# A change to a kernel

A Trainium2 kernel in Tile for eight cores. Each change is traced through the code before it is run; then its result is given, and at the end why.

## The reference

~~~python
import math
import jax, jax.numpy as jnp
from jax import lax
import numpy as np
D_MODEL = 1024
BATCH = 1
SEQ = 1024
DEPTH = 1
CHUNK = 64
HEAD_DIM = 64
N_HEADS_FOX = 8
N_HEADS_CHUNK = 8
WIDTH_FOX = N_HEADS_FOX * HEAD_DIM
WIDTH_CHUNK = N_HEADS_CHUNK * HEAD_DIM
LEFT_CHUNKS = 8
BAND_CHUNKS = LEFT_CHUNKS + 1
REL_CLIP = 128
Q_BLOCK = 128
D_FF = 2816
CONV_WIDTH = 3
LN_EPS = 1e-5
N_MOD = 6
PROJ_SIZES = (WIDTH_FOX, WIDTH_FOX, WIDTH_FOX, N_HEADS_FOX,
              WIDTH_CHUNK, WIDTH_CHUNK, WIDTH_CHUNK, D_MODEL, D_MODEL)
PROJ_COLS = sum(PROJ_SIZES)
kernel_name = "fox_chunkattn_gated_hybrid_deepnorm_adaln"
def _layer_norm(x, gain=None, bias=None):
    xf = x.astype(jnp.float32)
    mu = jnp.mean(xf, axis=-1, keepdims=True)
    var = jnp.mean(jnp.square(xf - mu), axis=-1, keepdims=True)
    y = (xf - mu) * lax.rsqrt(var + LN_EPS)
    if gain is not None:
        y = y * gain.astype(jnp.float32) + bias.astype(jnp.float32)
    return y.astype(x.dtype)
def _forgetting_attention(q, k, v, f_logit):
    b, s, h, dh = q.shape
    n_blk = s // Q_BLOCK
    log_f = jax.nn.log_sigmoid(f_logit.astype(jnp.float32))
    cum = jnp.cumsum(log_f, axis=1).transpose(0, 2, 1)
    scale = 1.0 / math.sqrt(dh)
    k_pos = jnp.arange(s)
    q_blocks = q.reshape(b, n_blk, Q_BLOCK, h, dh).transpose(1, 0, 2, 3, 4)
    cum_blocks = cum.reshape(b, h, n_blk, Q_BLOCK).transpose(2, 0, 1, 3)
    neg = jnp.finfo(jnp.float32).min
    def block(args):
        qb, cq, i = args
        q_pos = i * Q_BLOCK + jnp.arange(Q_BLOCK)
        logits = jnp.einsum('bqhd,bkhd->bhqk', qb, k).astype(jnp.float32) * scale
        logits = logits + cq[:, :, :, None] - cum[:, :, None, :]
        mask = k_pos[None, :] <= q_pos[:, None]
        logits = jnp.where(mask[None, None], logits, neg)
        p = jax.nn.softmax(logits, axis=-1).astype(v.dtype)
        return jnp.einsum('bhqk,bkhd->bqhd', p, v)
    out = lax.map(block, (q_blocks, cum_blocks, jnp.arange(n_blk)))
    return out.transpose(1, 0, 2, 3, 4).reshape(b, s, h * dh)
def _chunk_band_attention(q, k, v, rel_table):
    b, s, h, dh = q.shape
    n_c = s // CHUNK
    band = BAND_CHUNKS * CHUNK
    qc = q.reshape(b, n_c, CHUNK, h, dh)
    pad = ((0, 0), (LEFT_CHUNKS, 0), (0, 0), (0, 0), (0, 0))
    kp = jnp.pad(k.reshape(b, n_c, CHUNK, h, dh), pad)
    vp = jnp.pad(v.reshape(b, n_c, CHUNK, h, dh), pad)
    band_idx = jnp.arange(n_c)[:, None] + jnp.arange(BAND_CHUNKS)[None, :]
    kb = kp[:, band_idx].reshape(b, n_c, band, h, dh)
    vb = vp[:, band_idx].reshape(b, n_c, band, h, dh)
    valid = jnp.repeat(band_idx >= LEFT_CHUNKS, CHUNK, axis=1)
    q_off = LEFT_CHUNKS * CHUNK + np.arange(CHUNK)
    rel = np.clip(q_off[:, None] - np.arange(band)[None, :], -REL_CLIP, REL_CLIP) + REL_CLIP
    bias = rel_table[:, rel].astype(jnp.float32)
    scale = 1.0 / math.sqrt(dh)
    logits = jnp.einsum('bcqhd,bckhd->bchqk', qc, kb).astype(jnp.float32) * scale
    logits = logits + bias[None, None]
    logits = jnp.where(valid[None, :, None, None, :], logits, jnp.finfo(jnp.float32).min)
    p = jax.nn.softmax(logits, axis=-1).astype(v.dtype)
    out = jnp.einsum('bchqk,bckhd->bcqhd', p, vb)
    return out.reshape(b, s, h * dh)
def _causal_depthwise_conv(u, w, bias):
    s = u.shape[1]
    up = jnp.pad(u, ((0, 0), (CONV_WIDTH - 1, 0), (0, 0)))
    y = bias
    for j in range(CONV_WIDTH):
        y = y + w[j] * up[:, j:j + s]
    return y
def setup_float32(seed: int = 0) -> dict:
    key = jax.random.key(0)
    ks = jax.random.split(key, 20)
    beta = (8.0 * DEPTH) ** -0.25
    f32 = jnp.float32
    nrm = lambda k, shape: jax.random.normal(k, shape, f32)
    col_scale = np.concatenate([
        np.ones(2 * WIDTH_FOX), beta * np.ones(WIDTH_FOX), 0.5 * np.ones(N_HEADS_FOX),
        np.ones(2 * WIDTH_CHUNK), beta * np.ones(WIDTH_CHUNK), np.ones(2 * D_MODEL)]).astype(np.float32)
    w_in = nrm(ks[2], (DEPTH, D_MODEL, PROJ_COLS)) * (D_MODEL ** -0.5) * jnp.asarray(col_scale)
    b_f = jnp.linspace(1.0, 5.0, N_HEADS_FOX, dtype=f32)[None, :] + 0.1 * nrm(ks[3], (DEPTH, N_HEADS_FOX))
    rel_bias = 0.5 * nrm(ks[4], (DEPTH, N_HEADS_CHUNK, 2 * REL_CLIP + 1))
    w_br_fox = nrm(ks[5], (DEPTH, WIDTH_FOX, D_MODEL)) * WIDTH_FOX ** -0.5
    w_br_chunk = nrm(ks[6], (DEPTH, WIDTH_CHUNK, D_MODEL)) * WIDTH_CHUNK ** -0.5
    w_out = nrm(ks[7], (DEPTH, D_MODEL, D_MODEL)) * (D_MODEL ** -0.5) * beta
    w_up = nrm(ks[8], (DEPTH, D_MODEL, 2 * D_FF)) * D_MODEL ** -0.5
    conv_w = 0.3 * nrm(ks[9], (DEPTH, CONV_WIDTH, 2 * D_FF)) + jnp.array([0.0, 0.0, 1.0], f32)[None, :, None]
    conv_b = 0.01 * nrm(ks[10], (DEPTH, 2 * D_FF))
    w_down = nrm(ks[11], (DEPTH, D_FF, D_MODEL)) * (D_FF ** -0.5) * beta
    w_ada = 0.2 * nrm(ks[12], (DEPTH, D_MODEL, N_MOD * D_MODEL)) * D_MODEL ** -0.5
    b_ada = 0.01 * nrm(ks[13], (DEPTH, N_MOD * D_MODEL))
    ln1_g = 1.0 + 0.05 * nrm(ks[14], (DEPTH, D_MODEL))
    ln1_b = 0.01 * nrm(ks[15], (DEPTH, D_MODEL))
    ln2_g = 1.0 + 0.05 * nrm(ks[16], (DEPTH, D_MODEL))
    ln2_b = 0.01 * nrm(ks[17], (DEPTH, D_MODEL))
    x = nrm(ks[0], (BATCH, SEQ, D_MODEL))
    c = nrm(ks[1], (BATCH, D_MODEL))
    return {"x": x, "c": c, "w_in": w_in, "b_f": b_f, "rel_bias": rel_bias,
            "w_br_fox": w_br_fox, "w_br_chunk": w_br_chunk, "w_out": w_out,
            "w_up": w_up, "conv_w": conv_w, "conv_b": conv_b, "w_down": w_down,
            "w_ada": w_ada, "b_ada": b_ada, "ln1_g": ln1_g, "ln1_b": ln1_b,
            "ln2_g": ln2_g, "ln2_b": ln2_b}
def reference_float32(x, c, w_in, b_f, rel_bias, w_br_fox, w_br_chunk, w_out, w_up, conv_w,
              conv_b, w_down, w_ada, b_ada, ln1_g, ln1_b, ln2_g, ln2_b):
    alpha = (2.0 * DEPTH) ** 0.25
    b, s, _ = x.shape
    split_points = list(np.cumsum(PROJ_SIZES)[:-1])
    cond = jax.nn.silu(c)
    for l in range(DEPTH):
        mod = cond @ w_ada[l] + b_ada[l]
        sh1, sc1, g1, sh2, sc2, g2 = jnp.split(mod[:, None, :], N_MOD, axis=-1)
        h = _layer_norm(x) * (1.0 + sc1) + sh1
        proj = h @ w_in[l]
        q_a, k_a, v_a, f_a, q_c, k_c, v_c, gate_a, gate_c = jnp.split(proj, split_points, axis=-1)
        heads_a = lambda t: t.reshape(b, s, N_HEADS_FOX, HEAD_DIM)
        heads_c = lambda t: t.reshape(b, s, N_HEADS_CHUNK, HEAD_DIM)
        o_a = _forgetting_attention(heads_a(q_a), heads_a(k_a), heads_a(v_a), f_a + b_f[l])
        o_c = _chunk_band_attention(heads_c(q_c), heads_c(k_c), heads_c(v_c), rel_bias[l])
        merged = (jax.nn.sigmoid(gate_a) * (o_a @ w_br_fox[l])
                  + jax.nn.sigmoid(gate_c) * (o_c @ w_br_chunk[l]))
        mix = merged @ w_out[l]
        x = _layer_norm(alpha * x + (1.0 + g1) * mix, ln1_g[l], ln1_b[l])
        h = _layer_norm(x) * (1.0 + sc2) + sh2
        u = _causal_depthwise_conv(h @ w_up[l], conv_w[l], conv_b[l])
        a, val = jnp.split(u, 2, axis=-1)
        y = (jax.nn.silu(a) * val) @ w_down[l]
        x = _layer_norm(alpha * x + (1.0 + g2) * y, ln2_g[l], ln2_b[l])
    return x
_drawn_inputs = setup_float32
def setup_float32(seed=0):
    import zlib
    import numpy as np
    out = dict(_drawn_inputs(seed))
    spreads = {}
    factors = {'rel_bias': 6.987, 'conv_b': 8.0, 'b_ada': 6.538, 'ln1_b': 5.338, 'ln2_b': 5.76}
    for name, (base, spread) in spreads.items():
        noise = np.random.default_rng([zlib.crc32(name.encode()), seed]).standard_normal(out[name].shape)
        drawn = base * np.exp(spread * noise) if base else spread * noise
        out[name] = __import__('jax').numpy.asarray(drawn.astype(out[name].dtype))
    for name, factor in factors.items():
        out[name] = (out[name] * factor).astype(out[name].dtype)
    return out
def setup_inputs():
    return {k: jnp.asarray(v).astype(jnp.bfloat16) for k, v in setup_float32(0).items()}
def reference(**inputs):
    out = reference_float32(**{k: v.astype(jnp.float32) for k, v in inputs.items()})
    return jax.tree.map(lambda v: v.astype(jnp.bfloat16), out)
~~~

## The kernel

This version passes the check below. Lines that stand in the diff are not repeated here, as marked.

~~~python
import math
from contextlib import ExitStack
import concourse.bass as bass
import concourse.tile as tile
from concourse import mybir
from concourse.replica_groups import get_cc_xor_peer_info
BF = mybir.dt.bfloat16
F32 = mybir.dt.float32
AF = mybir.ActivationFunctionType
OP = mybir.AluOpType
AX = mybir.AxisListType
ET = mybir.EngineType
RG = [list(range(8))]
ALL = ("core_a", "core_b", "hbm")
ALPHA = 2.0 ** 0.25
EPS = 1e-5
NEG = -1.0e30
SYNC = mybir.DependencyInfo(mybir.DependencyClass.Sync, mybir.DependencyReason.DATA)
def input_shard_spec():
    return {
        "x": (None, ALL, None),
        "c": (None, ALL),
        "w_ada": (None, ALL, None),
        "rel_bias": (None, ALL, None),
        "b_f": (None, ALL),
    }
def kernel(tc, ins, outs):
    with ExitStack() as ctx:
        _body(tc, ins, outs, ctx)
def _body(tc, ins, outs, ctx):
    nc = tc.nc
    V, A, G, T, SP = nc.vector, nc.scalar, nc.gpsimd, nc.tensor, nc.sync
    pid = SP.partition_id()
    w_in = ins["w_in"][0].rearrange("(k p) c -> p k c", p=128)
    w_up = ins["w_up"][0].rearrange("(k p) c -> p k c", p=128)
    ctx.enter_context(tc.manual_schedule(engines={ET.PE, ET.SP}))
    cst = ctx.enter_context(tc.sbuf_pool(name="cst", bufs=1))
    dr = ctx.enter_context(tc.tile_pool(name="dr", bufs=1, space=bass.MemoryType.DRAM))
    wk = ctx.enter_context(tc.sbuf_pool(name="wk", bufs=2))
    def tl(shape, dt, name):
        return cst.tile(shape, dt, name=name)
    def after(inst, dep, why="order"):
        tc.add_manual_dep(inst.ins, dep.ins.name, SYNC, reason=why)
    modE = tl([128, 8, 16], F32, "modE")
    modL = tl([128, 8, 32], F32, "modL")
# ... lines 46 to 56 stand in the diff
    A.dma_start(out=wada[:, 0:2048], in_=ins["w_ada"][0][:, 0:2048])
    bada = tl([48, 128], BF, "bada")
    A.dma_start(out=bada[:], in_=ins["b_ada"][0].rearrange("(j p) -> j p", p=128))
    W1 = tl([128, 8, 128], BF, "W1")
    W2 = tl([128, 8, 128], BF, "W2")
    W3 = tl([128, 8, 129], BF, "W3")
    WG = tl([128, 8, 2, 128], BF, "WG")
    SP.dma_start(out=W1[:, :, 0:64], in_=w_in[:, :, bass.ds(pid * 64, 64)])
# ... lines 65 to 70 stand in the diff
    T4 = tl([128, 128], BF, "T4")
    U = tl([128, 128], F32, "U")
    one32 = tl([128, 128], F32, "one32")
    onebf = tl([128, 128], BF, "onebf")
    half = tl([128, 1], F32, "half")
    def aff(t, cmp, base, fill, pat, cm):
        G.affine_select(out=t[:], in_=t[:], compare_op=cmp, fill=fill, base=base, pattern=pat, channel_multiplier=cm)
    V.memset(ident[:], 0.0)
    aff(ident, OP.not_equal, 0, 1.0, [[-1, 128]], 1)
    V.memset(half[:], -0.5)
    V.memset(J[:], 0.0)
    V.memset(Mst[:], 0.0)
    V.memset(T4[:], 0.0)
    V.memset(T4[0:64, 64:128], NEG)
# ... lines 85 to 99 stand in the diff
        for i, s in enumerate(srcs):
            V.bn_stats(st[:, i, :], s)
# ... lines 102 to 108 stand in the diff
        n = cc.remote_dma_broadcast_einops(out_ap, in_ap, remote_sem=s, **kw)
        cc.wait_inc(s, n, acquire=[out_ap])
    psctx = ExitStack()
# ... lines 112 to 117 stand in the diff
    th = wk.tile([128, 1], F32, name="th_c")
    A.activation(th[:], c_sb[:], AF.Tanh, scale=0.5)
# ... lines 120 to 213 stand in the diff
    mt = wk.tile([128, 16], F32, name="mtE")
    V.tensor_reduce(out=mt[:], in_=modE[:].rearrange("p r j -> p j r"), axis=AX.X, op=OP.add)
    V.tensor_tensor(out=mod[:, 0:16], in0=mt[:], in1=bT[:, 0:16], op=OP.add)
    h1T = tl([128, 8192], BF, "bigA").rearrange("p (k t) -> p k t", k=8)
    psq = [bank(i) for i in range(4)]
    for j in range(4):
        for kk in range(2):
            k = 2 * j + kk
            V.tensor_scalar(h1T[:, k, :].rearrange("p (r t) -> p r t", r=8), ev1[j][:, :, kk, :],
                            mod[:, 8 + k:9 + k], mod[:, k:k + 1], OP.mult, OP.add)
            for w, W in enumerate((W2, W1)):
                for hf in range(2):
                    T.matmul(psq[2 * w + hf][:], lhsT=W[:, k, :], rhs=h1T[:, k, hf * 512:(hf + 1) * 512],
                             start=k == 0, stop=k == 7)
    for w in range(2):
        QT, KT = ((QTc, KTn), (QTa, KTa))[w]
        for hf in range(2):
            s = slice(hf * 512, hf * 512 + 512)
            p = psq[2 * w + hf]
            A.mul(QT[0:64, s], p[0:64, :], 0.125)
# ... lines 234 to 241 stand in the diff
        for i in range(n):
            t = t0 + i
            for k in range(8):
                T.matmul(pv[:, i, :], lhsT=h1T[:, k, t * 128:(t + 1) * 128], rhs=W3[:, k, :],
                         start=k == 0, stop=k == 7)
# ... lines 247 to 257 stand in the diff
        fa = wk.tile([128, 8], F32, name="fa")
        V.scalar_tensor_tensor(fa[:], fl[:], -1.0, fl[:], OP.mult, OP.max)
        fe = wk.tile([128, 8], F32, name="fe")
        A.activation(fe[:], fa[:], AF.Exp, scale=-1.0)
        fn = wk.tile([128, 8], F32, name="fn")
        A.activation(fn[:], fe[:], AF.Ln, bias=1.0)
        ls = wk.tile([128, 8], F32, name="ls")
        V.scalar_tensor_tensor(ls[:], fl[:], 0.0, fn[:], OP.min, OP.subtract)
        return ls
    ls = cum_scalar()
    def cum_mm():
        pc = bank(6, (128, 8))
        T.matmul(pc[:], lhsT=U[:], rhs=ls[:], start=True, stop=False)
        for t in range(7):
            T.matmul(pc[:, t + 1:8], lhsT=one32[:], rhs=ls[:, t:t + 1].broadcast_to([128, 7 - t]),
                     start=False, stop=t == 6)
        ncum = wk.tile([128, 8], F32, name="ncum")
        V.tensor_scalar(ncum[:], pc[:], -1.0, None, OP.mult)
        V.tensor_copy(hml[:, :, 64], ncum[:])
        r1 = wk.tile([128, 8], F32, name="r1")
        V.tensor_tensor(out=r1[:], in0=ncum[:], in1=hml[:, :, 64], op=OP.subtract)
        V.tensor_copy(hml[:, :, 65], r1[:])
        V.tensor_tensor(out=hml[:, :, 66], in0=r1[:], in1=hml[:, :, 65], op=OP.subtract)
    def cum_rows():
        for hf in range(2):
            pr = bank(6)
# ... lines 284 to 290 stand in the diff
    g1b = tl([128, 1024], BF, "g1b")
    g2b = tl([128, 1024], BF, "g2b")
    cw = tl([128, 6, 4], F32, "cw")
    PJ = [(0, 128), (128, 128), (256, 96)]
    def gate_half(g, hf):
        box = {}
        def mm(k):
            if k == 0:
                box["p"] = bank(6)
            T.matmul(box["p"][:], lhsT=WG[:, k, g, :], rhs=h1T[:, k, hf * 512:(hf + 1) * 512], start=k == 0, stop=k == 7)
            if k == 7:
                A.activation(tg[:, g, hf * 512:(hf + 1) * 512], box["p"][:], AF.Tanh, scale=0.5)
                if g == 1 and hf == 1:
                    send(tgr[:], tg[:].rearrange("p g (s t) -> p g s t", s=8), rearrange="R p g S t -> S p R g t")
        return [lambda k=k: mm(k) for k in range(8)]
    def mod_late():
        mt2 = wk.tile([128, 32], F32, name="mtL")
        V.tensor_reduce(out=mt2[:], in_=modL[:].rearrange("p r j -> p j r"), axis=AX.X, op=OP.add)
        V.tensor_tensor(out=mod[:, 16:48], in0=mt2[:], in1=bT[:, 16:48], op=OP.add)
        V.tensor_scalar(mod[:, 32:40], mod[:, 32:40], 1.0, None, OP.add)
    def colscale(o, dst, hf):
        gs = wk.tile([128, 4], F32, name="gs")
        V.tensor_scalar(gs[:], mod[:, o + 4 * hf:o + 4 * hf + 4], 1.0, 0.5 / ALPHA, OP.add, OP.mult)
        pgb = bank(6)
        for i in range(4):
            dg = wk.tile([128, 128], BF, name="dg", bufs=4)
            V.tensor_scalar(dg[:], ident[:], gs[:, i:i + 1], None, OP.mult)
            T.matmul(pgb[:, i * 128:(i + 1) * 128], lhsT=onebf[:], rhs=dg[:], start=True, stop=True)
        A.copy(dst[:, hf * 512:(hf + 1) * 512], pgb[:])
        if dst is g1b:
            s = slice(hf * 512, hf * 512 + 512)
            for k in range(8):
                e = G if k % 2 else V
                e.tensor_tensor(out=wo[:, k, s], in0=wo[:, k, s], in1=g1b[:, s], op=OP.mult)
    def convw():
        pcw = bank(6, (128, 6, 4), BF)
        for h in range(2):
# ... lines 328 to 356 stand in the diff
        while fill and n > 0:
            w, f = fill.pop(0)
            f()
            n -= w
    items = [(1, i) for i in range(8)] + [(0, i) for i in range(8)]
    st = {}
    rot = [0]
    def s1(n):
        head, i = items[n]
        qs = slice(i * 128, (i + 1) * 128)
        kt0 = 0 if head == 0 else max(0, i - 4)
        nk = i + 1 - kt0
        mz = mzs[n % 4]
        parts = [(0, nk)] if nk <= 4 else [(0, 4), (4, nk)]
        mx = wk.tile([128, 2], F32, name="mx", bufs=4) if len(parts) == 2 else None
        for pi, (a, b) in enumerate(parts):
            pS = bank(rot[0] % 3)
# ... lines 374 to 380 stand in the diff
                for kt in range(kt0 + a, kt0 + b):
# ... lines 382 to 388 stand in the diff
                    elif dl == 4:
                        T.matmul(pS[:, cs], lhsT=T4[:], rhs=ident[:], start=False, stop=True)
            dst = mz[:, 96:97] if mx is None else mx[:, pi:pi + 1]
            V.tensor_reduce(out=dst, in_=pS[:, 0:(b - a) * 128], axis=AX.X, op=OP.max, negate=True)
        if mx is not None:
            V.tensor_tensor(out=mz[:, 96:97], in0=mx[:, 0:1], in1=mx[:, 1:2], op=OP.min)
    def s2(n):
        head, i = items[n]
        qs = slice(i * 128, (i + 1) * 128)
        pr = bank(7, (128, 128))
        T.matmul(pr[0:97, :], lhsT=mzs[n % 4][:], rhs=ident[:], start=True, stop=True)
        A.copy((QTc if head else QTa)[96:97, qs], pr[96:97, :])
    def s3(n):
        head, i = items[n]
        qs = slice(i * 128, (i + 1) * 128)
        kt0 = 0 if head == 0 else max(0, i - 4)
        nk = i + 1 - kt0
        P = atp.tile([128, 8, 128], BF, name="P", bufs=3)
        st[n] = P
        for c0 in range(0, nk, 4):
            c1 = min(nk, c0 + 4)
            st["t"] = st.get("t", 0) + 1
            pT = bank(3 + st["t"] % 2)
            for jj in range(c0, c1):
                kt = kt0 + jj
                dl = i - kt
# ... lines 415 to 426 stand in the diff
                        T.matmul(pT[:, cs], lhsT=ident[:], rhs=T4[:], start=False, stop=True)
            A.activation(P[:, c0:c1, :], pT[:, 0:(c1 - c0) * 128].rearrange("p (a b) -> p a b", b=128), AF.Exp)
    def s4(n):
        head, i = items[n]
        kt0 = 0 if head == 0 else max(0, i - 4)
# ... lines 432 to 450 stand in the diff
            s1(n)
        filler(2)
        if 0 <= n - 1 < N:
            s2(n - 1)
        if 0 <= n - 2 < N:
            s3(n - 2)
        filler(1 if n < N else 2)
        if 0 <= n - 3 < N:
            s4(n - 3)
    while fill:
        filler(1)
    atctx.close()
    ffp = ctx.enter_context(tc.sbuf_pool(name="ffp", bufs=1))
    x1 = tl([128, 1024], BF, "x1")
    mine2 = tl([128, 8, 128], BF, "mine1")
# ... lines 466 to 473 stand in the diff
        ma = wk.tile([128, 4, 128], BF, name="ma")
        gate2 = V.scalar_tensor_tensor(ma[:], tgr[:, c4, 0, :], 1.0, p[:], OP.add, OP.mult)
        V.tensor_tensor(out=mT[:, c4, :], in0=ma[:], in1=mcb[:, c4, :], op=OP.add)
        if hf == 0:
            wu = tl([128, 6144], BF, "bigB")[:, 0:5632].rearrange("p (k h c) -> p k h c", k=8, h=2)
            wd_src = ins["w_down"][0].rearrange("(r q) c -> q r c", q=352)
            wd = [None] * 3
            def load_wd(j):
                o, n = PJ[j]
                wd[j] = tl([128, 8192], BF, ("bigA", "wd1", "wd2")[j]).rearrange("p (k c) -> p k c", k=8)
                ds = []
                for q in range(4):
                    ds.append(SP.dma_start(out=wd[j][0:n, 2 * q:2 * q + 2, :], in_=wd_src[o:o + n, 2 * q:2 * q + 2, :]))
                return ds[0]
            for h in range(2):
                d = SP.dma_start(out=wu[:, :, h, :], in_=w_up[:, :, bass.ds(pid * 352 + h * 2816, 352)])
# ... lines 490 to 516 stand in the diff
    gate3 = None
    for h in range(2):
        pt2 = bank(4 + h, (128, 4, 128), BF)
        for k in range(4):
            T.transpose(out=pt2[:, k, :], in_=xn2[:, (4 * h + k) * 128:(4 * h + k + 1) * 128], identity=ident[:])
        for k in range(4):
            kk = 4 * h + k
            if k % 2 == 0:
                V.tensor_scalar(mine2[:, kk, :], pt2[:, k, :], mod[:, 32 + kk:33 + kk], mod[:, 24 + kk:25 + kk], OP.mult, OP.add)
            else:
                gate3 = A.activation(mine2[:, kk, :], pt2[:, k, :], AF.Identity, scale=mod[:, 32 + kk:33 + kk], bias=mod[:, 24 + kk:25 + kk])
# ... lines 528 to 533 stand in the diff
    for n in ("ln2_g", "ln2_b"):
        SP.dma_start(out=lng[n][:], in_=ins[n].broadcast_to([128, 1024]))
    psctx.close()
    ps5 = ctx.enter_context(tc.psum_pool(name="ps5", bufs=2))
    for j, (o, n) in enumerate(PJ):
        u = []
        pss = [ps5.tile([128, 1024], F32, name=f"pu{h}") for h in range(2)]
        def up(h, k, hf):
            T.matmul(pss[h][0:n, hf * 512:(hf + 1) * 512], lhsT=wu[:, k, h, o:o + n],
                     rhs=ev2[k // 2][:, hf * 4:hf * 4 + 4, k % 2, :],
                     start=k == 0, stop=k == 7)
        if j == 0:
            for k in range(8):
                for h in range(2):
                    for hf in range(2):
                        up(h, k, hf)
        else:
            for h in range(2):
                for hf in range(2):
                    for k in range(8):
                        up(h, k, hf)
        if n < 128:
            gT = ffp.tile([128, 1024], BF, name="gT", bufs=2)
            V.memset(gT[n:128, :], 0.0)
        else:
            gT = ffp.tile([128, 1024], BF, name="gT", bufs=2)
        for h in range(2):
            p = pss[h]
            cj = 3 * h + j
            t0 = ffp.tile([128, 1024], F32, name="t0", bufs=2)
            A.activation(t0[0:n, :], p[0:n, :], AF.Identity, scale=cw[0:n, cj, 2:3], bias=cw[0:n, cj, 3:4])
            V.scalar_tensor_tensor(t0[0:n, 1:1024], p[0:n, 0:1023], cw[0:n, cj, 1:2], t0[0:n, 1:1024], OP.mult, OP.add)
            ub = ffp.tile([128, 1024], BF, name=f"ub{h}", bufs=2)
            V.scalar_tensor_tensor(ub[0:n, 2:1024], p[0:n, 0:1022], cw[0:n, cj, 0:1], t0[0:n, 2:1024], OP.mult, OP.add)
            V.tensor_copy(ub[0:n, 0:2], t0[0:n, 0:2])
            u.append(ub)
        tha = ffp.tile([128, 1024], BF, name="tha", bufs=1)
        A.activation(tha[0:n, :], u[0][0:n, :], AF.Tanh, scale=0.5)
        sa = ffp.tile([128, 1024], BF, name="sa", bufs=1)
        V.scalar_tensor_tensor(sa[0:n, :], tha[0:n, :], 1.0, u[0][0:n, :], OP.add, OP.mult)
        V.tensor_tensor(out=gT[0:n, :], in0=sa[0:n, :], in1=u[1][0:n, :], op=OP.mult)
        send(gr[j][:], gT[:].rearrange("p (s t) -> p s t", s=8), rearrange="R p S t -> S p R t")
    xo = tl([128, 1024], BF, "xo")
    py = ps5.tile([128, 1024], F32, name="pu0")
    for j, (o, n) in enumerate(PJ):
        for r in range(8):
            for h in range(2):
                T.matmul(py[:, h * 512:(h + 1) * 512], lhsT=gr[j][0:n, r, :], rhs=wd[j][0:n, r, h * 512:(h + 1) * 512],
                         start=j == 0 and r == 0, stop=j == 2 and r == 7)
    z2 = ffp.tile([128, 1024], F32, name="t0", bufs=2)
    for h in range(2):
        s = slice(h * 512, (h + 1) * 512)
# ... lines 586 to 606 stand in the diff
~~~

## The check

Each version is built for the chip and then run in the instruction-level simulator with its race detector on. The run must end, and the outputs must be finite and agree with the reference within bounds. A version can fail by a data race, a semaphore race, a deadlock, NaN or inf, wrong values, a read of memory that it has not written, or a refusal by the build. The simulator fills memory that was never written with NaN and refuses most reads of bytes that still belong to an earlier tile. Tile gives a tile its slot at its first write; tiles of one tag take their slots in the order in which the code first writes them, while other ready work may be reordered; a deadlock over slots is found when the kernel is built.

## Change 1, to the kernel above

~~~diff
--- before.py
+++ after.py
@@ -46,11 +46,19 @@
     ev1 = [tl([128, 8, 2, 128], BF, f"ev1_{j}") for j in range(4)]
     ev2 = ev1
     tgr = tl([128, 8, 2, 128], BF, "tgr")
-    oTr = [tl([128, 8, 128], BF, f"oTr{h}") for h in range(2)]
+    oTr = [tl([128, 8, 64], BF, f"oTr{h}") for h in range(2)]
     gr = [tl([128, 8, 128], BF, f"gr{j}") for j in range(3)]
     shared = [modE, modL, tgr] + oTr + ev1 + gr
     x_sb = tl([128, 1024], BF, "x_sb")
     SP.dma_start(out=x_sb[:], in_=ins["x"][0])
+    H0 = tl([128, 128], BF, "H0")
+    H1 = tl([128, 128], BF, "H1")
+    crow = tl([65, 1], BF, "crow")
+    ext = dr.tile([256], BF, name="ext")
+    rel = ins["rel_bias"][0, 0]
+    erow = tl([1, 256], BF, "erow")
+    SP.dma_start(out=erow[:, 0:128], in_=ins["rel_bias"][0, :, 129:257])
+    SP.dma_start(out=crow[64:65, :], in_=ins["rel_bias"][0, :, 256:257])
     c_sb = tl([128, 1], BF, "c_sb")
     A.dma_start(out=c_sb[:], in_=ins["c"].rearrange("o p -> p o"))
     wada = tl([128, 6144], BF, "bigB")
@@ -65,6 +73,13 @@
     SP.dma_start(out=W1[:, :, 64:128], in_=w_in[:, :, bass.ds(pid * 64 + 512, 64)])
     SP.dma_start(out=W2[:, :, 0:64], in_=w_in[:, :, bass.ds(pid * 64 + 1544, 64)])
     SP.dma_start(out=W2[:, :, 64:128], in_=w_in[:, :, bass.ds(pid * 64 + 2056, 64)])
+    V.tensor_copy(erow[:, 128:256], erow[:, 127:128].broadcast_to([1, 128]))
+    SP.dma_start(out=ext[:].rearrange("(o f) -> o f", o=1), in_=erow[:])
+    SP.dma_start(out=H0[:], in_=bass.AP(rel.tensor, rel.offset + 1, [[1, 128], [1, 128]]))
+    bf_sb = tl([128, 1], BF, "bf_sb")
+    SP.dma_start(out=bf_sb[:], in_=ins["b_f"].broadcast_to([128, 1]))
+    extap = ext[:]
+    SP.dma_start(out=H1[:], in_=bass.AP(extap.tensor, extap.offset, [[1, 128], [1, 128]]))
     ident = tl([128, 128], BF, "ident")
     J = tl([128, 128], BF, "J")
     Mst = tl([128, 128], BF, "Mst")
@@ -85,15 +100,12 @@
     V.memset(U[:], 1.0)
     V.memset(one32[:], 1.0)
     V.memset(onebf[:], 1.0)
-    def rstd_of(mv, scale2, nm):
+    rs_i = [None]
+    def rstd_of(mv, eps, nm):
         ve = wk.tile([128, 1], F32, name="ve_" + nm)
-        V.tensor_scalar(ve[:], mv[:, 1:2], scale2, EPS, OP.mult, OP.add)
+        V.tensor_scalar(ve[:], mv[:, 1:2], eps, None, OP.add)
         rs = wk.tile([128, 1], F32, name="rs_" + nm)
-        G.tensor_tensor(out=rs[:], in0=ve[:], in1=half[:], op=OP.pow)
-        if scale2 != 1.0:
-            rs2 = wk.tile([128, 1], F32, name="rs2_" + nm)
-            V.tensor_scalar(rs2[:], rs[:], math.sqrt(scale2), None, OP.mult)
-            return rs2
+        rs_i[0] = G.tensor_tensor(out=rs[:], in0=ve[:], in1=half[:], op=OP.pow)
         return rs
     def stats(srcs, nm):
         st = wk.tile([128, len(srcs), 6], F32, name="st_" + nm)
@@ -102,7 +114,7 @@
         mv = wk.tile([128, 2], F32, name="mv_" + nm)
         V.bn_aggr(mv[:], st[:])
         return mv
-    cc = ctx.enter_context(tc.collective(replica_groups=RG, shared_outs=[t[:] for t in shared], sems=17))
+    cc = ctx.enter_context(tc.collective(replica_groups=RG, shared_outs=[t[:] for t in shared], sems=23))
     sems = list(cc.sems)
     def send(out_ap, in_ap, **kw):
         s = sems.pop(0)
@@ -112,6 +124,14 @@
     ps = psctx.enter_context(tc.psum_pool(name="ps", bufs=1))
     def bank(b, shape=(128, 512), dt=F32):
         return ps.tile(list(shape), dt, name=f"b{b}")
+    wz = tl([128, 512], BF, "wz")
+    V.memset(wz[:], 0.0)
+    def warm(n, dep=None, b=7):
+        w = bank(b)
+        for i in range(n):
+            m = T.matmul(w[:], lhsT=wz[:, 0:128], rhs=wz[:], start=True, stop=True)
+            if i == 0 and dep is not None:
+                after(m, dep)
     modm = tl([128, 48], F32, "modm")
     bT = tl([128, 48], F32, "bT")
     mod = tl([128, 48], F32, "mod")
@@ -120,94 +140,65 @@
     cond = tl([128, 1], BF, "cond")
     V.scalar_tensor_tensor(cond[:], th[:], 1.0, c_sb[:], OP.add, OP.mult)
     mv = stats([x_sb[:, 0:512], x_sb[:, 512:1024]], "x")
-    rs = rstd_of(mv, 1.0, "x")
+    rs = rstd_of(mv, EPS, "x")
     xn = tl([128, 1024], BF, "xn")
-    V.tensor_scalar(xn[:], x_sb[:], mv[:, 0:1], rs[:], OP.subtract, OP.mult)
     mine1 = tl([128, 8, 128], BF, "mine1")
-    pm = bank(6, (128, 48))
-    def modE_part():
-        for j in range(16):
-            T.matmul(pm[:, j:j + 1], lhsT=wada[:, j * 128:(j + 1) * 128], rhs=cond[:], start=True, stop=True)
-        A.mul(modm[:, 0:16], pm[:, 0:16], 0.5)
-        send(modE[:], modm[:, 0:16], repeat="R p j -> S p R j")
+    warm(14)
+    for h in range(2):
+        V.tensor_scalar(xn[:, h * 512:(h + 1) * 512], x_sb[:, h * 512:(h + 1) * 512], mv[:, 0:1], rs[:], OP.subtract, OP.mult)
     gate1 = None
-    for h in range(2):
-        pt = bank(4 + h, (128, 4, 128), BF)
-        for k in range(4):
-            T.transpose(out=pt[:, k, :], in_=xn[:, (4 * h + k) * 128:(4 * h + k + 1) * 128], identity=ident[:])
-        for q in range(2):
-            j = 2 * h + q
-            if q == 0:
-                V.tensor_copy(mine1[:, 2 * j:2 * j + 2, :], pt[:, 0:2, :])
-            else:
-                gate1 = A.copy(mine1[:, 2 * j:2 * j + 2, :], pt[:, 2:4, :])
-            send(ev1[j][:], mine1[:, 2 * j:2 * j + 2, :], repeat="R p k t -> S p R k t")
-        if h == 0:
-            modE_part()
-    d = SP.dma_start(out=W3[:, :, 0:64], in_=w_in[:, :, bass.ds(pid * 64 + 1024, 64)])
+    for j in range(4):
+        pt = bank(j, (128, 2, 128), BF)
+        for k in range(2):
+            T.transpose(out=pt[:, k, :], in_=xn[:, (2 * j + k) * 128:(2 * j + k + 1) * 128], identity=ident[:])
+        if j % 2 == 0:
+            V.tensor_copy(mine1[:, 2 * j:2 * j + 2, :], pt[:])
+        else:
+            gate1 = A.copy(mine1[:, 2 * j:2 * j + 2, :], pt[:])
+        send(ev1[j][:], mine1[:, 2 * j:2 * j + 2, :], repeat="R p k t -> S p R k t")
+        if j == 0:
+            pm = bank(6, (128, 48))
+            for i in range(16):
+                T.matmul(pm[:, i:i + 1], lhsT=wada[:, i * 128:(i + 1) * 128], rhs=cond[:], start=True, stop=True)
+            A.mul(modm[:, 0:16], pm[:, 0:16], 0.5)
+            send(modE[:], modm[:, 0:16], repeat="R p j -> S p R j")
+    warm(8)
+    d = SP.dma_start(out=wada[:, 2048:6144], in_=ins["w_ada"][0][:, 2048:6144])
     after(d, gate1)
+    SP.dma_start(out=W3[:, :, 0:64], in_=w_in[:, :, bass.ds(pid * 64 + 1024, 64)])
     SP.dma_start(out=W3[:, :, 64:128], in_=w_in[:, :, bass.ds(pid * 64 + 2568, 64)])
     SP.dma_start(out=W3[:, :, 128:129], in_=w_in[:, :, bass.ds(pid + 1536, 1)])
-    bf_sb = tl([128, 1], BF, "bf_sb")
-    SP.dma_start(out=bf_sb[:], in_=ins["b_f"].broadcast_to([128, 1]))
-    H0 = tl([128, 128], BF, "H0")
-    H1 = tl([128, 128], BF, "H1")
-    crow = tl([65, 1], BF, "crow")
-    ext = dr.tile([256], BF, name="ext")
-    rel = ins["rel_bias"][0, 0]
-    erow = tl([1, 256], BF, "erow")
-    SP.dma_start(out=erow[:, 0:128], in_=ins["rel_bias"][0, :, 129:257])
-    SP.dma_start(out=crow[64:65, :], in_=ins["rel_bias"][0, :, 256:257])
-    SP.dma_start(out=H0[:], in_=bass.AP(rel.tensor, rel.offset + 1, [[1, 128], [1, 128]]))
-    SP.dma_start(out=wada[:, 2048:6144], in_=ins["w_ada"][0][:, 2048:6144])
-    V.tensor_copy(erow[:, 128:256], erow[:, 127:128].broadcast_to([1, 128]))
-    SP.dma_start(out=ext[:].rearrange("(o f) -> o f", o=1), in_=erow[:])
     SP.dma_start(out=WG[:, :, 0, :], in_=w_in[:, :, bass.ds(pid * 128 + 3080, 128)])
-    extap = ext[:]
-    SP.dma_start(out=H1[:], in_=bass.AP(extap.tensor, extap.offset, [[1, 128], [1, 128]]))
     SP.dma_start(out=WG[:, :, 1, :], in_=w_in[:, :, bass.ds(pid * 128 + 4104, 128)])
-    cwr = tl([4, 2, 352], BF, "cwr")
-    for h in range(2):
-        SP.dma_start(out=cwr[0:3, h, :], in_=ins["conv_w"][0][:, bass.ds(pid * 352 + h * 2816, 352)])
-        SP.dma_start(out=cwr[3:4, h, :], in_=ins["conv_b"][:, bass.ds(pid * 352 + h * 2816, 352)])
-    wbr = [tl([128, 4, 1024], BF, f"wbr{h}") for h in range(2)]
-    wo = tl([128, 8, 1024], BF, "wo")
-    wo_src = ins["w_out"][0].rearrange("(k p) c -> p k c", p=128)
-    for q in range(4):
-        SP.dma_start(out=wo[:, 2 * q:2 * q + 2, :], in_=wo_src[:, 2 * q:2 * q + 2, :])
-    for h, n in ((1, "w_br_chunk"), (0, "w_br_fox")):
-        src = ins[n][0].rearrange("(k p) c -> p k c", p=128)
-        for q in range(2):
-            SP.dma_start(out=wbr[h][:, 2 * q:2 * q + 2, :], in_=src[:, 2 * q:2 * q + 2, :])
-    lng = {}
-    for n in ("ln1_g", "ln1_b", "ln2_g", "ln2_b"):
-        lng[n] = tl([128, 1024], BF, n)
-    for n in ("ln1_g", "ln1_b"):
-        SP.dma_start(out=lng[n][:], in_=ins[n].broadcast_to([128, 1024]))
     aff(J, OP.not_equal, -127, 1.0, [[1, 128]], 1)
     aff(Mst, OP.is_ge, 0, NEG, [[1, 128]], -1)
     aff(U, OP.is_ge, 0, 0.0, [[1, 128]], -1)
     atctx = ExitStack()
     atp = atctx.enter_context(tc.sbuf_pool(name="atp", bufs=1))
-    QTa = atp.tile([97, 1024], BF, name="QTa")
-    KTa = atp.tile([97, 1024], BF, name="KTa")
-    QTc = atp.tile([97, 1024], BF, name="QTc")
-    KTn = atp.tile([97, 1024], BF, name="KTn")
-    KTf = atp.tile([97, 1024], BF, name="KTf")
-    VA = [atp.tile([128, 8, 128], BF, name=f"V{h}") for h in range(2)]
+    QTa = atp.tile([128, 1024], BF, name="QTa")
+    KTa = atp.tile([128, 1024], BF, name="KTa")
+    QTc = atp.tile([128, 1024], BF, name="QTc")
+    KTn = atp.tile([128, 1024], BF, name="KTn")
+    KTf = atp.tile([128, 1024], BF, name="KTf")
+    VA = [atp.tile([128, 8, 65], BF, name=f"V{h}") for h in range(2)]
     hml = tl([128, 8, 67], BF, "hml")
     mzs = [tl([128, 97], BF, f"mz{i}") for i in range(4)]
-    for q in (QTc, QTa):
-        V.memset(q[64:96, :], 1.0)
+    ONE2 = 1.00195693969726562
+    def late_set(ap, val):
+        after(V.memset(ap, val), gate1)
+    for q, n in ((QTc, 65), (QTa, 67)):
+        late_set(q[64:128, :], 0.0)
+        late_set(q[64:n, :].bitcast(F32), ONE2)
     for k in (KTn, KTf, KTa):
-        V.memset(k[64:96, :], 0.0)
-        V.memset(k[96:97, :], 1.0)
+        late_set(k[64:128, :], 0.0)
+        late_set(k[96:97, :].bitcast(F32), ONE2)
     for v in VA:
-        V.memset(v[:, :, 64:128], 1.0)
-    V.memset(hml[:], 0.0)
+        late_set(v[:, :, 64:65], 1.0)
+    late_set(hml[:], 0.0)
     for m in mzs:
-        V.memset(m[:], 0.0)
-    pb = bank(7, (128, 48), BF)
+        late_set(m[:], 0.0)
+    late_set(H0[0:64, 0:64], NEG)
+    pb = bank(5, (128, 48), BF)
     T.transpose(out=pb[:], in_=bada[:], identity=ident[0:48, 0:48])
     V.tensor_copy(bT[:], pb[:])
     V.tensor_scalar(bT[:, 8:16], bT[:, 8:16], 1.0, None, OP.add)
@@ -234,8 +225,32 @@
             V.tensor_copy(KT[0:64, s], p[64:128, :])
             if w == 0:
                 V.tensor_copy(KTf[0:64, s], KTn[0:64, s])
-    V.memset(H0[0:64, 0:64], NEG)
     V.tensor_copy(KTf[64:65, :], crow[64:65, :].broadcast_to([1, 1024]))
+    pm2 = bank(6, (128, 32))
+    for j in range(16, 48):
+        T.matmul(pm2[:, j - 16:j - 15], lhsT=wada[:, j * 128:(j + 1) * 128], rhs=cond[:], start=True, stop=True)
+    gate0 = V.tensor_scalar(modm[:, 16:48], pm2[:], 0.5, None, OP.mult)
+    send(modL[:], modm[:, 16:48], repeat="R p j -> S p R j")
+    cwr = tl([4, 2, 352], BF, "cwr")
+    for h in range(2):
+        d = SP.dma_start(out=cwr[0:3, h, :], in_=ins["conv_w"][0][:, bass.ds(pid * 352 + h * 2816, 352)])
+        if h == 0:
+            after(d, gate0)
+        SP.dma_start(out=cwr[3:4, h, :], in_=ins["conv_b"][:, bass.ds(pid * 352 + h * 2816, 352)])
+    wbr = [tl([128, 4, 1024], BF, f"wbr{h}") for h in range(2)]
+    wo = tl([128, 8, 1024], BF, "wo")
+    wo_src = ins["w_out"][0].rearrange("(k p) c -> p k c", p=128)
+    for q in range(4):
+        SP.dma_start(out=wo[:, 2 * q:2 * q + 2, :], in_=wo_src[:, 2 * q:2 * q + 2, :])
+    for h, n in ((1, "w_br_chunk"), (0, "w_br_fox")):
+        src = ins[n][0].rearrange("(k p) c -> p k c", p=128)
+        for q in range(2):
+            SP.dma_start(out=wbr[h][:, 2 * q:2 * q + 2, :], in_=src[:, 2 * q:2 * q + 2, :])
+    lng = {}
+    for n in ("ln1_g", "ln1_b", "ln2_g", "ln2_b"):
+        lng[n] = tl([128, 1024], BF, n)
+    for n in ("ln1_g", "ln1_b"):
+        SP.dma_start(out=lng[n][:], in_=ins[n].broadcast_to([128, 1024]))
     fcol = tl([128, 8], F32, "fcol")
     for g, (t0, n) in enumerate(((0, 3), (3, 3), (6, 2))):
         pv = bank(4 + g % 2, (128, 3, 129))
@@ -247,11 +262,6 @@
         V.tensor_copy(fcol[:, t0:t0 + n], pv[:, 0:n, 128])
         V.tensor_copy(VA[1][:, t0:t0 + n, 0:64], pv[:, 0:n, 64:128])
         A.copy(VA[0][:, t0:t0 + n, 0:64], pv[:, 0:n, 0:64])
-    pm2 = bank(6, (128, 32))
-    for j in range(16, 48):
-        T.matmul(pm2[:, j - 16:j - 15], lhsT=wada[:, j * 128:(j + 1) * 128], rhs=cond[:], start=True, stop=True)
-    V.tensor_scalar(modm[:, 16:48], pm2[:], 0.5, None, OP.mult)
-    send(modL[:], modm[:, 16:48], repeat="R p j -> S p R j")
     def cum_scalar():
         fl = wk.tile([128, 8], F32, name="fl")
         V.tensor_scalar(fl[:], fcol[:], bf_sb[:], None, OP.add)
@@ -284,7 +294,7 @@
             for i in range(4):
                 T.matmul(pr[0:67, i * 128:(i + 1) * 128], lhsT=hml[:, hf * 4 + i, :], rhs=ident[:], start=True, stop=True)
             A.copy(KTa[64:67, hf * 512:(hf + 1) * 512], pr[64:67, :])
-    oT = [atp.tile([64, 1024], BF, name=f"oT{h}") for h in range(2)]
+    oT = [atp.tile([128, 8, 64], BF, name=f"oT{h}") for h in range(2)]
     tg = tl([128, 2, 1024], BF, "tg")
     mT = tl([128, 8, 128], BF, "mT")
     mcb = tl([128, 8, 128], BF, "mcb")
@@ -328,29 +338,32 @@
             for j, (o, n) in enumerate(PJ):
                 T.transpose(out=pcw[0:n, 3 * h + j, :], in_=cwr[:, h, o:o + n], identity=ident[0:4, 0:4])
                 V.tensor_copy(cw[0:n, 3 * h + j, :], pcw[0:n, 3 * h + j, :])
-    def pack(h):
-        V.tensor_copy(oTr[h][64:128, 0:8:2, :], oTr[h][0:64, 1:8:2, :])
+    oTk = [tl([128, 4, 128], BF, f"oTk{h}") for h in range(2)]
+    def pack(h, b):
+        p = bank(b, (128, 4, 128), BF)
+        for kt in range(4):
+            T.transpose(out=p[:, kt, :], in_=oTr[h][:, 2 * kt:2 * kt + 2, :].rearrange("p r d -> p (r d)"), identity=ident[:])
+        V.tensor_copy(oTk[h][:, 0:2, :], p[:, 0:2, :])
+        A.copy(oTk[h][:, 2:4, :], p[:, 2:4, :])
     def br_mm(h, hf, b):
         p = bank(b, (128, 4, 128))
         for ct in range(4):
             cs = slice((hf * 4 + ct) * 128, (hf * 4 + ct + 1) * 128)
             for kt in range(4):
-                T.matmul(p[:, ct, :], lhsT=wbr[h][:, kt, cs], rhs=oTr[h][:, 2 * kt, :], start=kt == 0, stop=kt == 3)
+                T.matmul(p[:, ct, :], lhsT=wbr[h][:, kt, cs], rhs=oTk[h][:, kt, :], start=kt == 0, stop=kt == 3)
         return p
     def br_chunk(hf):
         if hf == 0:
-            pack(1)
+            pack(1, 6)
         p = br_mm(1, hf, 6)
         c4 = slice(hf * 4, hf * 4 + 4)
         V.scalar_tensor_tensor(mcb[:, c4, :], tgr[:, c4, 1, :], 1.0, p[:], OP.add, OP.mult)
-    fill = []
-    fill += [(1, lambda: None)] * 4
-    fill += [(3, cum_mm), (3, cum_rows)]
-    for f in gate_half(0, 0) + gate_half(0, 1):
-        fill.append((1, f))
-    fill += [(1, mod_late), (2, lambda: colscale(16, g1b, 0)), (2, lambda: colscale(16, g1b, 1))]
-    for f in gate_half(1, 0) + gate_half(1, 1):
-        fill.append((1, f))
+    def gate_fill(g, hf):
+        return [(1, f) for f in gate_half(g, hf)]
+    fill = gate_fill(0, 0)
+    fill += [(2, cum_mm), (1, mod_late), (2, cum_rows)]
+    fill += [(2, lambda: colscale(16, g1b, 0)), (2, lambda: colscale(16, g1b, 1))]
+    fill += gate_fill(0, 1) + gate_fill(1, 0) + gate_fill(1, 1)
     fill += [(2, lambda: colscale(40, g2b, 0)), (2, lambda: colscale(40, g2b, 1)), (1, convw)]
     fill += [(4, lambda: br_chunk(0)), (4, lambda: br_chunk(1))]
     def filler(n):
@@ -374,7 +387,7 @@
             rot[0] += 1
             if head == 0:
                 last = b == nk
-                T.matmul(pS[:, 0:(b - a) * 128], lhsT=QTa[0:67, qs], rhs=KTa[0:67, a * 128:b * 128], start=True, stop=not last)
+                T.matmul(pS[:, 0:(b - a) * 128], lhsT=QTa[:, qs], rhs=KTa[:, a * 128:b * 128], start=True, stop=not last)
                 if last:
                     T.matmul(pS[:, (b - a - 1) * 128:(b - a) * 128], lhsT=Mst[:], rhs=ident[:], start=False, stop=True)
             else:
@@ -382,7 +395,7 @@
                     dl = i - kt
                     cs = slice((kt - kt0 - a) * 128, (kt - kt0 - a + 1) * 128)
                     KT = KTn if dl < 2 else KTf
-                    T.matmul(pS[:, cs], lhsT=QTc[0:65, qs], rhs=KT[0:65, kt * 128:(kt + 1) * 128],
+                    T.matmul(pS[:, cs], lhsT=QTc[:, qs], rhs=KT[:, kt * 128:(kt + 1) * 128],
                              start=True, stop=dl in (2, 3))
                     if dl < 2:
                         T.matmul(pS[:, cs], lhsT=(H0 if dl == 0 else H1)[:], rhs=J[:], start=False, stop=True)
@@ -415,12 +428,12 @@
                 cs = slice((jj - c0) * 128, (jj - c0 + 1) * 128)
                 ks = slice(kt * 128, (kt + 1) * 128)
                 if head == 0:
-                    T.matmul(pT[:, cs], lhsT=KTa[0:97, ks], rhs=QTa[0:97, qs], start=True, stop=dl != 0)
+                    T.matmul(pT[:, cs], lhsT=KTa[:, ks], rhs=QTa[:, qs], start=True, stop=dl != 0)
                     if dl == 0:
                         T.matmul(pT[:, cs], lhsT=ident[:], rhs=Mst[:], start=False, stop=True)
                 else:
                     KT = KTn if dl < 2 else KTf
-                    T.matmul(pT[:, cs], lhsT=KT[0:97, ks], rhs=QTc[0:97, qs], start=True, stop=dl in (2, 3))
+                    T.matmul(pT[:, cs], lhsT=KT[:, ks], rhs=QTc[:, qs], start=True, stop=dl in (2, 3))
                     if dl < 2:
                         T.matmul(pT[:, cs], lhsT=J[:], rhs=(H0 if dl == 0 else H1)[:], start=False, stop=True)
                     elif dl == 4:
@@ -432,19 +445,18 @@
         nk = i + 1 - kt0
         if i % 4 == 0:
             st["po"] = bank(5)
-        po = st["po"]
+        po = st["po"][:, 0:260].rearrange("p (t c) -> p t c", c=65)
         P = st[n]
         for jj in range(nk):
-            T.matmul(po[:, (i % 4) * 128:(i % 4 + 1) * 128], lhsT=VA[head][:, kt0 + jj, :], rhs=P[:, jj, :],
-                     start=jj == 0, stop=jj == nk - 1)
+            T.matmul(po[:, i % 4, :], lhsT=P[:, jj, :], rhs=VA[head][:, kt0 + jj, :], start=jj == 0, stop=jj == nk - 1)
         if i % 2 == 1:
-            ws = slice((i % 4 - 1) * 128, (i % 4 + 1) * 128)
-            hs = slice((i - 1) * 128, (i + 1) * 128)
-            rc = atp.tile([64, 256], F32, name="rc", bufs=2)
-            V.reciprocal(rc[:], po[64:128, ws])
-            V.tensor_tensor(out=oT[head][:, hs], in0=po[0:64, ws], in1=rc[:], op=OP.mult)
+            w = i % 4 - 1
+            rc = wk.tile([128, 2], F32, name="rc", bufs=2)
+            V.reciprocal(rc[:], po[:, w:w + 2, 64])
+            V.tensor_tensor(out=oT[head][:, i - 1:i + 1, :], in0=po[:, w:w + 2, 0:64],
+                            in1=rc[:].rearrange("p (t o) -> p t o", o=1).broadcast_to([128, 2, 64]), op=OP.mult)
         if i == 7:
-            send(oTr[head][0:64], oT[head][:].rearrange("p (s t) -> p s t", s=8), rearrange="R p S t -> S p R t")
+            send(oTr[head][:], oT[head][:], rearrange="R p S d -> S p R d")
     N = len(items)
     for n in range(N + 3):
         if n < N:
@@ -466,8 +478,8 @@
     pz = [bank(2), bank(3)]
     for h in range(2):
         T.matmul(pz[h][:], lhsT=ident[:], rhs=x_sb[:, h * 512:(h + 1) * 512], start=True, stop=False)
-    pack(0)
-    pas = []
+    warm(5)
+    pack(0, 4)
     for hf in range(2):
         p = br_mm(0, hf, hf)
         c4 = slice(hf * 4, hf * 4 + 4)
@@ -490,27 +502,33 @@
                 if h == 0:
                     after(d, gate2)
             load_wd(0)
-    for k in range(8):
-        for h in range(2):
+    for h in range(2):
+        for k in range(8):
             T.matmul(pz[h][:], lhsT=mT[:, k, :], rhs=wo[:, k, h * 512:(h + 1) * 512], start=False, stop=k == 7)
-    def layer(srcs, g, b, dst, nm):
+    def layer(srcs, g, b, dst, nm, hot=0):
         mv = stats(srcs, nm)
-        rs = rstd_of(mv, ALPHA * ALPHA, nm)
+        rs = rstd_of(mv, EPS / (ALPHA * ALPHA), nm)
         nb = wk.tile([128, 1], F32, name="nb_" + nm)
-        V.scalar_tensor_tensor(nb[:], mv[:, 0:1], -1.0, rs[:], OP.mult, OP.mult)
+        d = V.scalar_tensor_tensor(nb[:], mv[:, 0:1], -1.0, rs[:], OP.mult, OP.mult)
+        if hot:
+            warm(hot, d)
         for h in range(2):
             s = slice(h * 512, (h + 1) * 512)
             xa = wk.tile([128, 512], BF, name="xa_" + nm)
-            if h == 0:
+            if h == 1:
                 A.activation(xa[:], srcs[h], AF.Identity, scale=rs[:], bias=nb[:])
             else:
                 V.tensor_scalar(xa[:], srcs[h], mv[:, 0:1], rs[:], OP.subtract, OP.mult)
             V.tensor_tensor(out=xa[:], in0=xa[:], in1=lng[g][:, s], op=OP.mult)
-            V.tensor_tensor(out=dst[:, s], in0=xa[:], in1=lng[b][:, s], op=OP.add)
-    layer([pz[0][:], pz[1][:]], "ln1_g", "ln1_b", x1, "z1")
+            d = V.tensor_tensor(out=dst[:, s], in0=xa[:], in1=lng[b][:, s], op=OP.add)
+            if hot:
+                warm(hot, d)
+    warm(2)
+    layer([pz[0][:], pz[1][:]], "ln1_g", "ln1_b", x1, "z1", hot=4)
     mv = stats([x1[:, 0:512], x1[:, 512:1024]], "x1")
-    rs = rstd_of(mv, 1.0, "x1")
+    rs = rstd_of(mv, EPS, "x1")
     xn2 = tl([128, 1024], BF, "xn")
+    warm(4, rs_i[0])
     for h in range(2):
         s = slice(h * 512, (h + 1) * 512)
         V.tensor_scalar(xn2[:, s], x1[:, s], mv[:, 0:1], rs[:], OP.subtract, OP.mult)
@@ -528,6 +546,7 @@
             if kk % 2 == 1:
                 j = kk // 2
                 send(ev2[j][:], mine2[:, 2 * j:2 * j + 2, :], repeat="R p k t -> S p R k t")
+    warm(8)
     d = load_wd(1)
     after(d, gate3)
     load_wd(2)
@@ -586,21 +605,17 @@
         V.tensor_tensor(out=z2[:, s], in0=py[:, s], in1=g2b[:, s], op=OP.mult)
         V.tensor_tensor(out=z2[:, s], in0=z2[:, s], in1=x1[:, s], op=OP.add)
     layer([z2[:, 0:512], z2[:, 512:1024]], "ln2_g", "ln2_b", xo, "z2")
-    osem = sems.pop(0)
     outr = [ev1[r // 2][:].rearrange("p r k t -> p (r k t)")[:, (r % 2) * 1024:(r % 2 + 1) * 1024] for r in range(8)]
     oview = outs[0][0].rearrange("(r p) f -> p r f", p=128)
     for arm in tc.SwitchCoreId([ET.Pool, ET.SP]):
         r = arm.logical % 8
         if r:
             peer = get_cc_xor_peer_info(arm.logical, r, node_id_4=arm.node_id_4)
-            cc.remote_dma(outr[r], xo[:], remote_sem=osem, pid=peer.peer_pid,
+            cc.remote_dma(outr[r], xo[:], remote_sem=sems[r - 1], pid=peer.peer_pid,
                           routing_id=peer.peer_routing_id, dma_engine_mask=peer.peer_dma_mask)
         else:
             SP.dma_start(out=oview[:, 0, :], in_=xo[:])
-            total = 0
-            for q in range(1, 8):
+            for q in (1, 2, 3, 4, 5, 6, 7):
                 peer = get_cc_xor_peer_info(arm.logical ^ q, q, node_id_4=arm.node_id_4)
-                total += bin(peer.peer_dma_mask).count("1")
-            cc.wait_inc(osem, total, acquire=outr[1:])
-            for q in range(1, 8):
+                cc.wait_inc(sems[q - 1], bin(peer.peer_dma_mask).count("1"), acquire=[outr[q]])
                 SP.dma_start(out=oview[:, q, :], in_=outr[q])
~~~

### Trace

1. The hunks in order.
- `oTr` becomes [128, 8, 64]. H0, H1, crow, ext and erow, and their loads, move to the front of SP's order.
- The bias-table copy, ext store, H0/H1 loads and bf_sb follow the W1/W2 loads.
- `rstd_of` takes an eps. `sems=17` becomes 23.
- `wz` and `warm` are new, `warm` on bank 7.
- Transposes move to banks 0–3, with `modE` after j=0. The second `wada` load moves up, the weight loads move down.
- The attention operands grow to 128 rows. V tiles have 65 columns. `late_set` and `ONE2` replace the fills with 1.0.
- `pm2` and the modL send move before the V projection.
- `oT` becomes token-major. `pack` transposes into `oTk`. The fill order changes.
- s1 and s3 contract 128 rows. s4 swaps operands and uses 65 columns.
- The tail gains warm calls, `layer` a new eps, and the output seven semaphores.

2. Semaphores: do 23 suffice? The sends are ev1 4, modE 1, modL 1, oTr 2, tgr 1, ev2 4 and gr 3, which makes 16. The output uses `sems[r - 1]` for r = 1..7, the seven left. Sender and receiver both index by the xor distance, and each wait counts its own peer's mask. 16 + 7 = 23, so each wait has its own counter.

3. Early loads: can SP block itself? `V.tensor_copy(erow[:, 128:256], ...)` reads erow[127], which an SP load issued earlier writes. The store to `ext` waits for that copy, and the H1 load follows through Tile's tracking. H1 reads up to index 127 + 127 = 254 of 256. No edge runs backwards. The `H0[0:64, 0:64]` memset follows its load and comes before the first matmul that reads H0.

4. `rstd_of`: the old result was sqrt(s)·(s·var + eps)^-0.5 with s = ALPHA². The new one is (var + eps/s)^-0.5, which is equal. For x and x1, eps is EPS. Closed by algebra.

5. Warm matmuls: `wz` is memset before its first use, and [128, 512] fp32 fills exactly one 2 KiB bank. The tile named b7 is never read, and the later `pr` takes the slot after those writes. `warm(hot, d)` waits on a Vector instruction that depends on earlier PE work only. `warm(4, rs_i[0])` waits on the Pool instruction behind x1, also earlier. No cycle.

6. `wada`: columns 2048:6144 load after gate1, and pm2 reads j = 16..47, the same columns. The SP load `cwr` waits for gate0, which needs pm2, whose loads precede `cwr` on SP. That order closes.

7. Token-major output: for i=0, `lhsT=P[:, jj, :]` is [key, query] and `rhs=VA` is [key, 65], so po[:, 0, :] is [query, 65] with the sum in column 64, set to 1.0 by `late_set`. Four slots use 260 of 512 columns. Does a second `start` damage a neighbour? By the Trainium skill's PSUM page it clears bits over the bank and not data, and each slot's group is finished before the next opens. At i=7, w = 2 reads slots 2 and 3. After the send, oTr[p, R, d] holds this core's 128 tokens for head R. `pack` transposes two heads (128 columns) at a time, so oTk[kt] has rows 2kt·64 onward, the row order of wbr[:, kt]. Shapes and order agree.

8. 128-row contraction: are rows 65..127 defined? QTc and QTa get zeros on 64:128. The K tiles get zeros on 64:128 and then row 96. Projections write 0:64. During s1(n), row 96 of QT for that block is still zero, since s2(n) writes it later, so K's row 96 adds nothing. In s3 rows 64..66 and 96 contribute as before, provided their values are as before.

9. Those values: `late_set(q[64:n, :].bitcast(F32), ONE2)` views 1024 bf16 as 512 fp32 words. The word should hold two bf16 ones, 0x3F803F80. Its fraction is 0x3F80 = 16256, and 16256 / 8388608 = 0.0019378662. The constant is 1.00195693969726562. Its fraction times 8388608 splits as 0.001953125 → 16384 and 0.00000381469726562 → 32, total 16416 = 0x4020. So the word is 0x3F804020. The high half is 0x3F80 = 1.0. The low half is 0x4020: exponent 0x80, fraction 0x20, which is 2 × 1.25 = 2.5. The two halves differ.

10. Which elements hold 2.5? The Trainium skill does not say the byte order. The wide zero-memset form it gives is for zero only, so it does not cover this value. In either order one parity of columns gets 2.5; with low bytes first it is the even ones: columns 0, 512 and 1022 get 2.5, while 1, 513 and 1023 get 1.0.

11. Does a later line overwrite these rows? In QTc row 64 and QTa rows 64..66 nothing printed writes after the fill; `A.mul(QT[0:64, s], ...)` stops at 64 and s2 writes row 96 only. For K row 96, KTa's `cum_rows` writes 64:67 and KTf's crow copy writes row 64. KTn, KTf and KTa keep the mixed row at 96.

12. Effect in s3: the shift for key k is (−max)·KT[96, k]. Odd keys get −max, even keys −2.5·max. With max = 4, even keys carry an extra factor exp(−6), about 0.0025. This depends on the key, so the row sum does not cancel it, and the even keys nearly vanish from the softmax. In addition, even queries scale the forget term and the far-distance bias by 2.5; near blocks with KTn have row 64 zero, so near and far biases no longer match.

13. Finite or not? Query 0 in fox has one key: l − 2.5·l = −1.5·l, a moderate exponent. Elsewhere odd keys keep the exact shift, and max is usually non-negative, so even keys shrink. s1 and s3 use the same Q rows, so the max matches. The denominators stay positive and no overflow follows on normal data.

14. Forecast. Semaphores, SP order, PSUM groups and layouts close in steps 2 to 8. Step 9 is certain on every schedule: the constant for the packed ones decodes to 1.0 and 2.5, so both attention branches weigh about half their keys wrongly. The inputs scale rel_bias up by 6.987, so the error should be large in the output. The run should end with finite, wrong numbers.

Verdict before the run: it gives wrong values (chance of passing: 4 in 100).

### Result

The version gave wrong values.

~~~text
AssertionError: relative error 1.029017e-01 > 2e-2
assert 0.1029016561266337 < 0.02
~~~

## Trying a fix

Step 9 found this fault. The finite relative error 1.029017e-01 against 2e-2 fits `ONE2`, whose word 0x3F804020 packs 1.0 with 2.5. Both bf16 halves must be 0x3F80, so the fraction must be 16256 / 8388608; correcting the constant mends all five fills at once.

~~~diff
--- before.py
+++ after.py
@@ -184,5 +184,5 @@
     hml = tl([128, 8, 67], BF, "hml")
     mzs = [tl([128, 97], BF, f"mz{i}") for i in range(4)]
-    ONE2 = 1.00195693969726562
+    ONE2 = 1.0019378662109375
     def late_set(ap, val):
         after(V.memset(ap, val), gate1)
~~~

The new constant is 1 + 127/65536, exactly representable in fp32 as 0x3F803F80, so every packed element becomes 1.0 in either byte order. The shift on K row 96 is then equal for all keys, and the query rows scale nothing. No instruction, tile or semaphore changes, so no new race or space risk arises. The remaining risk is a smaller numerical fault in the new output layout that the large error hid. Chance of passing: 93 in 100.

The patched version passed the check.

The pass confirms that the unequal halves of `ONE2` were the fault and that no other one hidden behind it fails this check. It does not prove any single hunk of the change, none of which was run alone, and the patched version was not run on a chip. The patch cures the fault: the packed fills, the 128-row contractions and the rest of the change stay, and no order is added. The five fills share the one constant, so no other place needs mending.

## Why change 1 failed

The deciding rule is the encoding in the code: an fp32 fill through `bitcast(F32)` writes its 32-bit pattern over two bf16 elements, and each takes its own half. The kernel before the change filled these rows with 1.0 by `V.memset` in bf16, so no bit pattern had to be right. A chip would be harmed too, since its matmuls would read the same wrong operands (not run).

The trace in hindsight. Step 9 decided it, and the passing run of the patched version, which changes only that constant, confirms it.

Step 5 is false in saying that `warm(hot, d)` waits on an instruction "that depends on earlier PE work only". Inside `layer`, `nb` reads `rs`, which the Pool `pow` writes, and the final add reads `lng`, loaded by SP. All of it is earlier work, so the conclusion of no cycle stands.

Step 12's "max = 4" is an assumed example, so "the even keys nearly vanish" was a guess about size; exp(−6), about 0.0025, is right for it. Step 10 is false in saying that the byte order is not given: the Trainium skill's page "VectorE: DVE Perf Modes" puts the lower-indexed of two packed bf16 elements in the low 16 bits of the 32-bit word, so the even columns held 2.5, as steps 10 and 12 go on to assume. Step 1 is false in saying that the loads of H0 and H1 move to the front of SP's order: only the erow and crow loads do, right after `x_sb`, while H0 and H1 load after W1 and W2, as its next bullet says. The passing run supports the closures in steps 2 to 8 for the simulator only.

To carry over. When a bf16 fill is replaced by a wider fill through `bitcast(F32)`, decode the fp32 constant to its bits and check that each 16-bit half is the bf16 value wanted there: for two ones, only 0x3F803F80 will do.
